# A change to a kernel

A Trainium2 kernel in Tile. Each change is traced through the code before it is run; then its result is given, and at the end why.

## The inputs

From the reference program:

~~~python
D_MODEL = 1024
BATCH = 1
SEQ = 256
DEPTH = 2
N_MIXERS = 2
N_POOL_LAYERS = (DEPTH + 1) // 2
N_MOBA_LAYERS = DEPTH // 2
POOL_WINDOWS = (2, 4, 8, 16)
N_POOL_GROUPS = len(POOL_WINDOWS)
POOL_GROUP = D_MODEL // N_POOL_GROUPS
HEAD_DIM = 64
N_HEADS = D_MODEL // HEAD_DIM
MOBA_BLOCK = 256
MOBA_TOPK = 3
Q_CHUNK = 128
NUM_BUCKETS = 32
MAX_DISTANCE = 1024
D_FF = 4 * D_MODEL
EPS = 1e-6
kernel_name = "hybrid_pool_moba_adaln_block"
_drawn_inputs = setup_inputs
def setup_inputs(seed: int = 0) -> dict:
    key = jax.random.key(seed)
    ks = jax.random.split(key, 16)
    f32 = jnp.float32
    D = D_MODEL
    nrm = lambda k, shape, s: jax.random.normal(k, shape, f32) * s
    return {
        "x": nrm(ks[0], (BATCH, SEQ, D), 1.0),
        "c": nrm(ks[1], (BATCH, D), 1.0),
        "rel_bias": nrm(ks[2], (NUM_BUCKETS, N_HEADS), 0.5),
        "w_mod": nrm(ks[3], (DEPTH, D, 6 * D), 0.5 * D ** -0.5),
        "b_mod": nrm(ks[4], (DEPTH, 6 * D), 0.02),
        "norm_mix": 1.0 + nrm(ks[5], (DEPTH, D), 0.02),
        "norm_mlp": 1.0 + nrm(ks[6], (DEPTH, D), 0.02),
        "w_pool": nrm(ks[7], (N_POOL_LAYERS, N_POOL_GROUPS, POOL_GROUP, POOL_GROUP), POOL_GROUP ** -0.5),
        "pool_scale": 1.0 + nrm(ks[8], (N_POOL_LAYERS, D), 0.05),
        "w_qkv": nrm(ks[9], (N_MOBA_LAYERS, D, 3 * D), D ** -0.5),
        "w_o": nrm(ks[10], (N_MOBA_LAYERS, D, D), D ** -0.5),
        "w_up": nrm(ks[11], (DEPTH, D, D_FF), D ** -0.5),
        "w_down": nrm(ks[12], (DEPTH, D_FF, D), D_FF ** -0.5),
        "norm_final": 1.0 + nrm(ks[13], (D,), 0.02),
    }
def setup_inputs(seed=0):
    import zlib
    import numpy as np
    out = dict(_drawn_inputs(seed))
    spreads = {}
    factors = {'norm_mix': 8.0,
     'norm_mlp': 4.482,
     'pool_scale': 4.186,
     'norm_final': 7.333,
     'rel_bias': 5.39}
    for name, (base, spread) in spreads.items():
        noise = np.random.default_rng([zlib.crc32(name.encode()), seed]).standard_normal(out[name].shape)
        drawn = base * np.exp(spread * noise) if base else spread * noise
        out[name] = __import__('jax').numpy.asarray(drawn.astype(out[name].dtype))
    for name, factor in factors.items():
        out[name] = (out[name] * factor).astype(out[name].dtype)
    return out
~~~

## The kernel

This version passes the check below.

~~~python
from collections import deque
from contextlib import ExitStack
import concourse.bass as bass
import concourse.tile as tile
from concourse import mybir
from concourse._compat import with_exitstack
F32 = mybir.dt.float32
F32R = mybir.dt.float32r
AF = mybir.ActivationFunctionType
ALU = mybir.AluOpType
AX = mybir.AxisListType
PSUM = bass.MemoryType.PSUM
P = 128
S = 256
D = 1024
KD = D // P
FF = 4 * D
KF = FF // P
H = 16
DH = 64
NP = H // 2
WINDOWS = (2, 4, 8, 16)
PAD = 8
EPS = 1e-6
NBUCKET = 32
REV = P - 1 + S
MASKED = -1e30
TPC = 16
HALF = TPC // 2
LO = S + 2
V_BMOD = 0
V_NMIX = V_BMOD + 2 * 6 * KD
V_NMLP = V_NMIX + 2 * KD
V_PSC = V_NMLP + 2 * KD
V_NF = V_PSC + KD
V_C = V_NF + KD
V_RC = V_C + KD
V_ID = V_RC + 4 * 16
V_ALL = V_ID + P
ON_PE = {(0, 0, 0), (0, 0, 1), (0, 4, 1), (0, 4, 2)}
G_UP0, G_UP1, G_QKV, G_WO = 6, 4, 4, 5
def k_major_first(ns, kt, g):
    return [(n, k) for k in range(kt) for n in ns[:g]] + [(n, k) for n in ns[g:] for k in range(kt)]
UP_ORDER = [k_major_first(list(range(KF)), KD, g) for g in (G_UP0, G_UP1)]
DN_ORDER = k_major_first(list(range(KD)), KF, 0)
QKV_SEQ = [(0, 0), (0, 1)]
for _p in range(1, NP):
    QKV_SEQ += [(_p, 0), (_p, 1), (_p - 1, 2)]
QKV_SEQ += [(NP - 1, 2)]
QKV_ORDER = k_major_first([3 * p + j for p, j in QKV_SEQ], KD, G_QKV)
WO_ORDER = k_major_first(list(range(KD)), KD, G_WO)
UP_STEPS = KF * KD // HALF
DN_STEPS = UP_STEPS
QKV_STEPS = 3 * NP * KD // HALF
WO_STEPS = KD * KD // HALF
STEP_DN0 = UP_STEPS
STEP_QKV = STEP_DN0 + DN_STEPS
STEP_WO = STEP_QKV + QKV_STEPS
STEP_UP1 = STEP_WO + WO_STEPS
STEP_DN1 = STEP_UP1 + UP_STEPS
N_STEPS = STEP_DN1 + DN_STEPS
def spread(first, last, n):
    return [first + (last - first) * i // n for i in range(n)]
LATE_MODS = [(i, m, j) for i, m in ((0, 5), (1, 1), (1, 0), (1, 2), (1, 4), (1, 3), (1, 5)) for j in range(4)]
LATE_STEPS = (
    spread(6, STEP_DN0, 14)
    + spread(STEP_DN0, STEP_QKV - 2, 24)
    + spread(STEP_QKV + 7, STEP_WO - 3, 10)
    + spread(STEP_UP1 + 8, STEP_DN1 - 2, 8)
)
AHEAD = 2
RAW_BUFS = 5
def load_order():
    order = []
    for j in range(4):
        order += [("m", 0, 1, j), ("m", 0, 0, j)]
    order.append(("p",))
    order += [("m", 0, 2, j) for j in range(4)]
    for j in range(4):
        order += [("m", 0, 4, j), ("m", 0, 3, j)]
        if j < 3:
            order.append(("w", j))
    late = 0
    for h in range(4, N_STEPS):
        while late < len(LATE_STEPS) and LATE_STEPS[late] <= h:
            if late % 2 == 0:
                order.append(("m",) + LATE_MODS[late // 2])
            late += 1
        if (h + AHEAD) % 2 == 0 and h + AHEAD < N_STEPS:
            order.append(("w", (h + AHEAD) // 2))
    return order
LOADS = load_order()
@with_exitstack
def tile_hybrid_pool_moba(
    ctx: ExitStack,
    tc: tile.TileContext,
    xT: bass.AP,
    c: bass.AP,
    small: bass.AP,
    rel_bias: bass.AP,
    w_mod: bass.AP,
    w_pool: bass.AP,
    w_all: bass.AP,
    onehot: bass.AP,
    out: bass.AP,
):
    nc = tc.nc
    const = ctx.enter_context(tc.tile_pool(name="const", bufs=1))
    raw_p = ctx.enter_context(tc.tile_pool(name="raw", bufs=RAW_BUFS))
    split_p = ctx.enter_context(tc.tile_pool(name="split", bufs=AHEAD + 1))
    xp = ctx.enter_context(tc.tile_pool(name="xp", bufs=1))
    act = ctx.enter_context(tc.tile_pool(name="act", bufs=1))
    tmp = ctx.enter_context(tc.tile_pool(name="tmp", bufs=2))
    dram = ctx.enter_context(tc.tile_pool(name="dram", bufs=1, space=bass.MemoryType.DRAM))
    ps = ctx.enter_context(tc.tile_pool(name="ps", bufs=8, space=PSUM))
    ctx.enter_context(tc.manual_schedule())
    def bank(name):
        return ps.tile([P, 512], F32, tag="ps", name=name)
    def al_tile(shape, name, dt=F32):
        return act.tile(shape, dt, tag="al", bufs=KF, name=name)
    def hl_tile(name):
        return act.tile([P, 2 * S + 4], F32R, tag="hl", bufs=KD, name=name)
    loaded = {}
    n_issued = [0]
    def issue():
        i = n_issued[0]
        if i == len(LOADS):
            return
        n_issued[0] += 1
        key = LOADS[i]
        src = {"m": lambda: w_mod[key[1], key[2] * 4 + key[3]], "p": lambda: w_pool[0], "w": lambda: w_all[key[1]]}
        t = raw_p.tile([P, TPC * P], F32, tag="raw", name="raw_" + "_".join(str(a) for a in key))
        nc.sync.dma_start(t, src[key[0]]())
        loaded[key] = t
    cb = const.tile([P, D], F32, name="cb")
    nc.scalar.dma_start(cb, bass.AP(tensor=c.tensor, offset=c.offset, ap=[[0, P], [1, D]]))
    vec = const.tile([P, V_ALL], F32, name="vec")
    nc.scalar.dma_start(vec, small)
    x = xp.tile([P, KD, S], F32, name="x")
    xs = [x[:, k] for k in range(KD)]
    for i in range(2):
        h = KD // 2
        nc.sync.dma_start(
            x[:, i * h : (i + 1) * h], xT[:, i * h * S : (i + 1) * h * S].rearrange("p (a b) -> p a b", a=h)
        )
    for _ in range(RAW_BUFS):
        issue()
    ident = vec[:, V_ID : V_ID + P]
    rc = vec[:, V_RC : V_RC + 64].rearrange("p (a b) -> p a b", a=4)
    ones = const.tile([P, 1], F32, name="ones")
    nc.vector.memset(ones, 1.0)
    epsc = const.tile([P, 1], F32, name="epsc")
    nc.vector.memset(epsc, EPS)
    warm = const.tile([P, 1], F32, name="warm")
    nc.scalar.activation(warm, ones, AF.Silu)
    cact = const.tile([P, D], F32, name="cact")
    nc.scalar.activation(cact, cb, AF.Silu)
    ccol = const.tile([P, KD], F32, name="ccol")
    nc.scalar.activation(ccol, vec[:, V_C : V_C + KD], AF.Silu)
    junk = cb
    rb = const.tile([NBUCKET, H], F32, name="rb")
    nc.gpsimd.dma_start(rb, rel_bias)
    oh = const.tile([NBUCKET, S], F32, name="oh")
    nc.gpsimd.dma_start(oh, onehot)
    brow = const.tile([H, REV], F32, name="brow")
    nc.gpsimd.memset(brow[:, : P - 1], MASKED)
    ready = deque()
    def split_half(raw, half, name):
        sl = slice(half * HALF * P, (half + 1) * HALF * P)
        hi = split_p.tile([P, HALF * P], F32R, tag="whi", name=f"{name}_hi")
        lo = split_p.tile([P, HALF * P], F32R, tag="wlo", name=f"{name}_lo")
        nc.scalar.copy(hi, raw[:, sl])
        nc.vector.tensor_sub(lo, raw[:, sl], hi.bitcast(F32))
        if half == 1:
            issue()
        return [(hi[:, t * P : (t + 1) * P], lo[:, t * P : (t + 1) * P]) for t in range(HALF)]
    def split(h):
        if h < N_STEPS:
            ready.extend(split_half(loaded["w", h // 2], h % 2, f"w{h}"))
    def mm_wide(b, w, hl, start, stop):
        hi, lo = w
        nc.tensor.matmul(b, hi, hl[:, : 2 * S], start=start, stop=False)
        nc.tensor.matmul(b[:, S:], lo, hl[:, :S], start=False, stop=stop)
    def mm_sum(dst, w, xh, xl, start, stop):
        hi, lo = w
        nc.tensor.matmul(dst, hi, xh, start=start, stop=False)
        nc.tensor.matmul(dst[:, :S], hi, xl, start=False, stop=False)
        nc.tensor.matmul(dst, lo, xh, start=False, stop=stop)
    mods = {(i, m): const.tile([P, KD], F32, name=f"mod{i}_{m}") for i in range(2) for m in range(6)}
    known = set()
    def mod_bias(layer, m, j):
        b0 = V_BMOD + (layer * 6 + m) * KD + 2 * j
        return vec[:, b0 : b0 + 2]
    def mod_dve(key, a):
        layer, m, j = key
        raw = loaded[("m",) + key].rearrange("p (a b) -> p a b", a=2)
        dst = mods[layer, m][:, 2 * j : 2 * j + 2]
        nc.vector.scalar_tensor_tensor(
            junk, raw[:, a], 1.0, cact, op0=ALU.mult, op1=ALU.mult, accum_out=dst[:, a : a + 1]
        )
        if a == 1:
            nc.vector.tensor_add(dst, dst, mod_bias(*key))
            known.add(key)
            issue()
    pm = {}
    def mod_pe(key):
        w = loaded[("m",) + key].rearrange("p (k n) -> p k n", k=KD)
        pm[key] = bank(f"pm{key[0]}_{key[1]}_{key[2]}")
        for a in range(2):
            for k in range(KD):
                nc.tensor.matmul(
                    pm[key][:, a : a + 1], w[:, k, a * P : (a + 1) * P], ccol[:, k : k + 1],
                    start=k == 0, stop=k == KD - 1,
                )
        issue()
    def mod(*key):
        if key in ON_PE:
            layer, m, j = key
            nc.vector.tensor_add(mods[layer, m][:, 2 * j : 2 * j + 2], pm[key][:, :2], mod_bias(*key))
            known.add(key)
            yield
        else:
            for a in range(2):
                mod_dve(key, a)
                yield
    def weave(*streams):
        streams = list(streams)
        while streams:
            for g in list(streams):
                try:
                    next(g)
                except StopIteration:
                    streams.remove(g)
    def gain(layer, m, v0, g, j0=0, j1=KD):
        assert all((layer, m, j) in known for j in range(j0 // 2, j1 // 2))
        v = v0 + layer * KD
        nc.vector.scalar_tensor_tensor(
            g[:, j0:j1], mods[layer, m][:, j0:j1], 1.0, vec[:, v + j0 : v + j1], op0=ALU.add, op1=ALU.mult
        )
    def modv(layer, m):
        assert all((layer, m, j) in known for j in range(4)), (layer, m)
        return mods[layer, m]
    class Rms:
        def __init__(self, name):
            self.name = name
            self.bank = None
            self.sq = {}
            self.acc = None
        def square(self, k):
            if k == 0:
                t = self.acc = xp.tile([P, S], F32, tag="ssq", bufs=1, name=f"{self.name}_acc")
            else:
                t = self.sq[k] = tmp.tile([P, S], F32, tag="sq", bufs=3, name=f"{self.name}_sq{k}")
            nc.scalar.activation(t, xs[k], AF.Square)
        def fold(self, k):
            if k > 0:
                nc.vector.tensor_add(self.acc, self.acc, self.sq.pop(k))
        def sums(self, sq, stop):
            first = self.bank is None
            if first:
                self.bank = bank(f"{self.name}_rms")
            for t in range(2):
                nc.tensor.matmul(
                    self.bank[:, t : t + 1], sq[:, t * P : (t + 1) * P], ones, start=first and t == 0, stop=stop,
                    skip_group_check=True,
                )
        def rstd(self):
            n = self.name
            s = tmp.tile([P, 2], F32, tag="s", name=f"{n}_s")
            nc.scalar.activation(s, self.bank[:, :2], AF.Sqrt, scale=1.0 / D, bias=epsc)
            v = tmp.tile([P, 2], F32, tag="v", name=f"{n}_v")
            nc.vector.tensor_scalar(v, self.bank[:, :2], -0.5 / D, -0.5 * EPS, op0=ALU.mult, op1=ALU.add)
            y = tmp.tile([P, 2], F32, tag="y", name=f"{n}_y")
            nc.vector.reciprocal(y, s)
            q = tmp.tile([P, 2], F32, tag="q", name=f"{n}_q")
            nc.vector.tensor_mul(q, y, y)
            nc.vector.tensor_mul(q, q, v)
            self.r = tmp.tile([P, 2], F32, tag="r", name=f"{n}_r")
            nc.vector.scalar_tensor_tensor(self.r, q, 1.5, y, op0=ALU.add, op1=ALU.mult)
        def spread(self):
            for t in range(2):
                nc.tensor.matmul(
                    self.bank[:, S + t * P : S + (t + 1) * P], self.r[:, t : t + 1].to_broadcast([P, P]), ident,
                    start=True, stop=True,
                )
            return self.bank[:, S : 2 * S]
        def to_sbuf(self):
            R = tmp.tile([P, S], F32, tag="R", name=f"{self.name}_R")
            nc.scalar.copy(R, self.bank[:, S : 2 * S])
            return R
    def scaled(k, R, name):
        t = al_tile([P, S], f"{name}_xr{k}")
        nc.vector.tensor_mul(t, xs[k], R)
        return t
    def modulated(name, k, xr, gs, sh, t):
        h = modulated_hi(name, k, xr, gs, sh, t)
        modulated_lo(h, t)
    def modulated_hi(name, k, xr, gs, sh, t):
        h = tmp.tile([P, S], F32, tag="h", bufs=3, name=f"{name}_h{k}")
        nc.scalar.activation(h, xr, AF.Identity, bias=sh[:, k : k + 1], scale=gs[:, k : k + 1])
        nc.scalar.copy(t[:, :S], h)
        return h
    def modulated_lo(h, t):
        nc.vector.tensor_sub(t[:, S : 2 * S], h, t[:, :S].bitcast(F32))
    def unnormed(name, k, gs):
        t = hl_tile(f"{name}_raw{k}")
        nc.scalar.activation(t[:, :S], xs[k], AF.Copy, scale=gs[:, k : k + 1])
        nc.vector.scalar_tensor_tensor(
            t[:, LO : LO + S], xs[k], gs[:, k : k + 1], t[:, :S].bitcast(F32), op0=ALU.mult, op1=ALU.subtract
        )
        return t
    def shift_columns(t, k, sh):
        nc.scalar.copy(t[:, S : S + 1], sh[:, k : k + 1])
        nc.vector.tensor_sub(t[:, S + 1 : LO], sh[:, k : k + 1], t[:, S : S + 1].bitcast(F32))
    def unnormed_out(b, R, name):
        u = tmp.tile([P, S], F32, tag="u", bufs=6, name=f"{name}_u")
        nc.vector.tensor_mul(u, b[:, :S], R)
        e = tmp.tile([P, 1], F32, tag="b", bufs=4, name=f"{name}_b")
        nc.vector.tensor_reduce(e, b[:, S:LO], axis=AX.X, op=ALU.add)
        return u, e
    def residual(b, k, gate):
        t = tmp.tile([P, S], F32, tag="rt", name="rt")
        nc.scalar.activation(t, b[:, S:], AF.Copy, scale=gate[:, k : k + 1])
        nc.vector.tensor_add(t, t, xs[k])
        nc.vector.scalar_tensor_tensor(xs[k], b[:, :S], gate[:, k : k + 1], t, op0=ALU.mult, op1=ALU.add)
    def residual_sum(src, k, gate):
        nc.vector.scalar_tensor_tensor(xs[k], src, gate[:, k : k + 1], xs[k], op0=ALU.mult, op1=ALU.add)
    rms = Rms("n0")
    sq = [al_tile([P, 2, S], f"n0_sq{i}") for i in range(4)]
    for i in range(4):
        nc.scalar.activation(sq[i], x[:, 2 * i : 2 * i + 2], AF.Square)
    nc.vector.tensor_add(sq[0], sq[0], sq[1])
    nc.vector.tensor_add(sq[2], sq[2], sq[3])
    nc.vector.tensor_add(sq[0], sq[0], sq[2])
    nc.vector.tensor_add(sq[0][:, 0], sq[0][:, 0], sq[0][:, 1])
    rms.sums(sq[0][:, 0], True)
    gs = const.tile([P, KD], F32, name="gs0_1")
    xr = [None] * KD
    pl = {}
    def norm0():
        rms.rstd()
        rms.spread()
        R = rms.to_sbuf()
        yield
        for k in range(KD):
            xr[k] = scaled(k, R, "n0")
    def pad_tile(name, clear):
        t = al_tile([P, 2, PAD + S], name)
        if clear:
            nc.gpsimd.memset(t[:, :, :PAD], 0.0)
        return t
    def mixer_in(g):
        w = WINDOWS[g]
        gain(0, 1, V_NMIX, gs, 2 * g, 2 * g + 2)
        sh = mods[0, 0]
        h = pad_tile(f"ph{g}", True)
        for a in range(2):
            k = 2 * g + a
            nc.scalar.activation(h[:, a, PAD:], xr[k], AF.Identity, bias=sh[:, k : k + 1], scale=gs[:, k : k + 1])
        yield
        cur, step = h, 1
        while step < w:
            nxt = pad_tile(f"win{g}_{step}", 2 * step < w)
            nc.vector.tensor_add(nxt[:, :, PAD:], cur[:, :, PAD:], cur[:, :, PAD - step : PAD + S - step])
            yield
            cur, step = nxt, 2 * step
        pd = al_tile([P, 2, S], f"pd{g}")
        nc.vector.scalar_tensor_tensor(
            pd, cur[:, :, PAD:], 1.0 / w, h[:, :, PAD:], op0=ALU.mult, op1=ALU.subtract
        )
        e = tmp.tile([P, 2, 16], F32, tag="pe", name=f"pe{g}")
        nc.vector.tensor_mul(
            e[:, :, : w - 1], cur[:, :, PAD : PAD + w - 1], rc[:, g : g + 1, : w - 1].to_broadcast([P, 2, w - 1])
        )
        nc.vector.tensor_sub(pd[:, :, : w - 1], e[:, :, : w - 1], h[:, :, PAD : PAD + w - 1])
        ph = al_tile([P, 2, S], f"plh{g}", F32R)
        nc.scalar.copy(ph, pd)
        yield
        pll = al_tile([P, 2, S], f"pll{g}", F32R)
        nc.vector.tensor_sub(pll, pd, ph.bitcast(F32))
        pl[g] = (ph, pll)
    def chain(*streams):
        for g in streams:
            yield from g
    wp = []
    def pool_weights(half):
        wp.extend(split_half(loaded["p",], half, f"wp{half}"))
        yield
    pools = {}
    def pool_products(g):
        b = bank(f"pool{g}")
        for n in range(2):
            for k in range(2):
                mm_sum(b[:, n * S : (n + 1) * S], wp[4 * g + 2 * n + k], pl[g][0][:, k], pl[g][1][:, k], k == 0, k == 1)
        pools[g] = b
    g1 = const.tile([P, KD], F32, name="g1p")
    def pool_out(g):
        cols = slice(2 * g, 2 * g + 2)
        nc.vector.tensor_mul(g1[:, cols], mods[0, 2][:, cols], vec[:, V_PSC + 2 * g : V_PSC + 2 * g + 2])
        for n in range(2):
            k = 2 * g + n
            residual_sum(pools[g][:, n * S : (n + 1) * S], k, g1)
            if k < KD - 1:
                rms.square(k)
            yield
        for n in range(2):
            k = 2 * g + n
            if k < KD - 1:
                rms.fold(k)
                yield
    weave(norm0(), mod(0, 1, 0))
    mod_pe((0, 0, 0))
    weave(mod(0, 1, 1))
    mod_pe((0, 0, 1))
    weave(mod(0, 0, 0))
    weave(mixer_in(0), mod(0, 1, 2))
    weave(mod(0, 0, 2))
    weave(mod(0, 0, 1))
    weave(mixer_in(1), mixer_in(2), mod(0, 1, 3))
    weave(mod(0, 0, 3))
    weave(mixer_in(3), pool_weights(0))
    weave(pool_weights(1), mod(0, 2, 0))
    for g in range(4):
        pool_products(g)
    rms = Rms("n1")
    weave(pool_out(0), mod(0, 2, 1))
    weave(pool_out(1), mod(0, 2, 2))
    weave(pool_out(2), mod(0, 2, 3))
    weave(pool_out(3))
    rms.square(KD - 1)
    rms.sums(rms.acc, False)
    rms.sums(rms.sq.pop(KD - 1), True)
    weave(mod(0, 4, 0))
    rms.rstd()
    rms.spread()
    R1 = rms.to_sbuf()
    hl = [None] * KD
    gs01 = const.tile([P, KD], F32, name="gs0_4")
    def mlp0_in(j):
        xr = [scaled(2 * j + a, R1, "n1") for a in range(2)]
        if j > 0:
            weave(mod(0, 3, j))
            weave(mod(0, 4, j))
        else:
            weave(mod(0, 3, j))
        gain(0, 4, V_NMLP, gs01, 2 * j, 2 * j + 2)
        for a in range(2):
            k = 2 * j + a
            hl[k] = hl_tile(f"h01_{k}")
            modulated("h01", k, xr[a], gs01, mods[0, 3], hl[k])
    now = [0]
    due = {}
    late = [0]
    def later(d, fn):
        due.setdefault(now[0] + d, []).append(fn)
    def late_mods(h):
        while late[0] < len(LATE_STEPS) and LATE_STEPS[late[0]] <= h:
            mod_dve(LATE_MODS[late[0] // 2], late[0] % 2)
            late[0] += 1
    def next_tile():
        t = now[0]
        todo = due.pop(t, [])
        while todo:
            for fn in todo:
                fn()
            todo = due.pop(t, [])
        if t % HALF == 0:
            h = t // HALF
            if h >= 4:
                late_mods(h)
                split(h + AHEAD)
        now[0] += 1
        return ready.popleft()
    def up(layer, hl, R):
        name = f"m{layer}u"
        g = (G_UP0, G_UP1)[layer]
        al = [None] * KF
        banks = {}
        def done(n):
            nm = f"{name}{n}"
            def join():
                b = None
                if R is None:
                    u = tmp.tile([P, S], F32, tag="u", bufs=6, name=f"{nm}_u")
                    nc.scalar.activation(u, banks[n][:, :S], AF.Relu)
                else:
                    u, b = unnormed_out(banks[n], R[0], nm)
                later(1, lambda: square(u, b))
            def square(u, b):
                if R is not None:
                    nc.scalar.activation(u, u, AF.Relu, bias=b)
                if n < g:
                    nc.vector.tensor_mul(u, u, u)
                else:
                    nc.scalar.activation(u, u, AF.Square)
                t = al_tile([P, 2 * S], f"{nm}_al", F32R)
                nc.scalar.copy(t[:, :S], u)
                later(HALF - 1, lambda: low(u, t))
            def low(u, t):
                nc.vector.tensor_sub(t[:, S:], u, t[:, :S].bitcast(F32))
                al[n] = t
            later(HALF * n if n < g else 0, join)
        for n, k in UP_ORDER[layer]:
            w = next_tile()
            if k == 0:
                banks[n] = bank(f"{name}{n}")
            t = hl[k]
            if R is None:
                mm_sum(banks[n][:, :S], w, t[:, :S], t[:, S : 2 * S], k == 0, k == KD - 1)
            else:
                mm_sum(banks[n][:, :LO], w, t[:, :LO], t[:, LO : LO + S], k == 0, k == KD - 1)
            if k == KD - 1:
                done(n)
        return al
    def matmul_out(banks, n, k, w, t, last_k, wide):
        if wide and n < KD - 1:
            mm_wide(banks[n], w, t, k == 0, k == last_k)
        else:
            mm_sum(banks[n][:, :S], w, t[:, :S], t[:, S:], k == 0, k == last_k)
    def tile_out(banks, n, gate, rms, after, wide, wait=0):
        if n < KD - 1:
            def res():
                if wide:
                    residual(banks[n], n, gate())
                else:
                    residual_sum(banks[n][:, :S], n, gate())
                later(2, lambda: (rms.square(n), after(n)))
                later(4, lambda: rms.fold(n))
            later(wait, res)
        else:
            residual_sum(banks[n][:, :S], n, gate())
            after(n)
            rms.square(n)
    def down(layer, al, rms, after):
        name = f"m{layer}d"
        banks = {}
        for n, k in DN_ORDER:
            w = next_tile()
            if k == 0:
                banks[n] = bank(f"{name}{n}")
            matmul_out(banks, n, k, w, al[k], KF - 1, True)
            if k == KF - 1:
                tile_out(banks, n, lambda: modv(layer, 5), rms, after, True)
    def norm_tail(rms, R):
        later(10, lambda: (rms.sums(rms.acc, False), rms.sums(rms.sq.pop(KD - 1), True)))
        later(11, rms.rstd)
        later(20, rms.spread)
        def keep():
            R[0] = rms.to_sbuf()
        later(20, keep)
    mlp0_in(0)
    split(0)
    split(1)
    later(12, lambda: (mod_pe((0, 4, 1)), mlp0_in(1), split(2)))
    later(16, lambda: split(3))
    later(24, lambda: (mod_pe((0, 4, 2)), mlp0_in(2), split(4)))
    later(32, lambda: (split(5), mlp0_in(3)))
    T = []
    def bias_row():
        pb = bank("pb")
        nc.tensor.matmul(pb[:H, :S], rb, oh, start=True, stop=True)
        nc.vector.tensor_copy(brow[:, P - 1 :], pb[:H, :S])
        bd = dram.tile([H, REV], F32, name="bd")
        nc.gpsimd.dma_start(bd, brow)
        def window(p):
            t = act.tile([P, 2, S], F32, tag="T", bufs=NP, name=f"T{p}")
            nc.sync.dma_start(
                t, bass.AP(tensor=bd.tensor, offset=bd.offset + 2 * p * REV, ap=[[1, P], [REV, 2], [1, S]])
            )
            T.append(t)
        for p in range(NP):
            later(32 + 12 * p, lambda p=p: window(p))
    later(100, bias_row)
    al = up(0, hl, None)
    raws = [None] * KD
    gs10 = const.tile([P, KD], F32, name="gs1_1")
    def before_qkv(n):
        if n == 0:
            gain(1, 1, V_NMIX, gs10)
        raws[n] = unnormed("h10", n, gs10)
        for k in range(n if n > KD - 3 else 0 if n == KD - 3 else KD, n + 1):
            shift_columns(raws[k], k, modv(1, 0))
    rms = Rms("n2")
    down(0, al, rms, before_qkv)
    R = [None]
    norm_tail(rms, R)
    class Pair:
        def __init__(self, p):
            self.p = p
            self.qk = None
            self.prob = []
        def dst(self, j):
            p = self.p
            if self.qk is None:
                self.qk = al_tile([P, 2, S], f"qk{p}")
            if j == 2:
                self.vT = tmp.tile([P, S], F32, tag="vT", name=f"vT{p}")
                return self.vT[:, ::-1]
            return self.qk[:, 0] if j == 0 else self.qk[:, 1, ::-1]
        def done(self, j, b):
            u, e = unnormed_out(b, R[0], f"qkv{self.p}_{j}")
            nc.scalar.activation(self.dst(j), u, AF.Identity, bias=e)
            if j == 1:
                later(10, self.scores)
            if j == 2:
                later(10, self.values)
        def scores(self):
            p = self.p
            self.sc = [bank(f"sc{p}_{e}") for e in range(2)]
            for t in range(2):
                n = (t + 1) * P
                for e in range(2):
                    rows = slice(e * DH, (e + 1) * DH)
                    nc.tensor.matmul(
                        self.sc[e][:, t * P : t * P + n], self.qk[rows, 0, t * P : (t + 1) * P],
                        self.qk[rows, 1, S - n :], start=True, stop=True,
                    )
            later(3, self.logits)
        def logits(self):
            p = self.p
            self.mx = []
            for t in range(2):
                n = (t + 1) * P
                L = al_tile([P, 2, n], f"L{p}_{t}")
                for e in range(2):
                    nc.vector.scalar_tensor_tensor(
                        L[:, e], self.sc[e][:, t * P : t * P + n], DH**-0.5, T[p][:, e, :n],
                        op0=ALU.mult, op1=ALU.add,
                    )
                mx = tmp.tile([P, 2], F32, tag="mx", bufs=4, name=f"mx{p}_{t}")
                nc.vector.tensor_reduce(mx, L, axis=AX.X, op=ALU.max, negate=True)
                self.mx.append(mx)
                self.prob.append(L)
            later(5, self.softmax)
        def softmax(self):
            p = self.p
            self.rs = []
            for t in range(2):
                L = self.prob[t]
                sm = tmp.tile([P, 2], F32, tag="sm", bufs=4, name=f"sm{p}_{t}")
                for e in range(2):
                    nc.scalar.activation(
                        L[:, e], L[:, e], AF.Exp, bias=self.mx[t][:, e : e + 1], accum_out=sm[:, e : e + 1]
                    )
                rs = tmp.tile([P, 2], F32, tag="rs", bufs=4, name=f"rs{p}_{t}")
                nc.vector.reciprocal(rs, sm)
                self.rs.append(rs)
            if p == NP - 1:
                nc.scalar.activation(warm, ones, AF.Sqrt)
            later(5, self.normalize)
        def normalize(self):
            for t in range(2):
                for e in range(2):
                    L = self.prob[t][:, e]
                    nc.scalar.activation(L, L, AF.Copy, scale=self.rs[t][:, e : e + 1])
            later(8, self.transposes)
        def transposes(self):
            p = self.p
            self.PT = []
            for e in range(2):
                pt = bank(f"pt{p}_{e}")
                for i, src in enumerate((self.prob[0][:, e, :], self.prob[1][:, e, P:], self.prob[1][:, e, :P])):
                    nc.tensor.transpose(pt[:, i * P : (i + 1) * P], src, ident)
                PT = al_tile([P, 3 * P], f"PT{p}_{e}")
                nc.scalar.copy(PT, pt[:, : 3 * P])
                self.PT.append(PT)
            self.have()
        def values(self):
            p = self.p
            pv = bank(f"pv{p}")
            for t in range(2):
                nc.tensor.transpose(pv[:, t * P : (t + 1) * P], self.vT[:, t * P : (t + 1) * P], ident)
            self.v = tmp.tile([P, 2, P], F32, tag="v2", name=f"v{p}")
            nc.scalar.copy(self.v.rearrange("p a b -> p (a b)"), pv[:, :S])
            self.have()
        def have(self):
            if hasattr(self, "v") and hasattr(self, "PT"):
                later(8, self.outputs)
        def outputs(self):
            p = self.p
            po = bank(f"po{p}")
            for e in range(2):
                cols = slice(e * DH, (e + 1) * DH)
                nc.tensor.matmul(po[cols, :S], self.v[:, 1, cols], self.PT[e][:, :S], start=True, stop=False)
                nc.tensor.matmul(po[cols, P:S], self.v[:, 0, cols], self.PT[e][:, S:], start=False, stop=True)
            def split_o():
                o = al_tile([P, 2 * S], f"ol{p}", F32R)
                nc.scalar.copy(o[:, :S], po[:, :S])
                nc.vector.tensor_sub(o[:, S:], po[:, :S], o[:, :S].bitcast(F32))
                ol[p] = o
            later(3, split_o)
    ol = [None] * NP
    pairs = [Pair(p) for p in range(NP)]
    banks = {}
    for i, (n, k) in enumerate(QKV_ORDER):
        w = next_tile()
        p, j = divmod(n, 3)
        if k == 0:
            banks[n] = bank(f"qkv{p}_{j}")
        t = raws[k]
        mm_sum(banks[n][:, :LO], w, t[:, :LO], t[:, LO : LO + S], k == 0, k == KD - 1)
        if k == KD - 1:
            later(4 * (i % G_QKV) if i < G_QKV * KD else 0, lambda p=p, j=j, b=banks[n]: pairs[p].done(j, b))
    raws = [None] * KD
    gs11 = const.tile([P, KD], F32, name="gs1_4")
    def before_mlp1(n):
        if n == 0:
            gain(1, 4, V_NMLP, gs11)
        raws[n] = unnormed("h11", n, gs11)
        shift_columns(raws[n], n, modv(1, 3))
    rms = Rms("n3")
    banks = {}
    for n, k in WO_ORDER:
        w = next_tile()
        if k == 0:
            banks[n] = bank(f"wo{n}")
        matmul_out(banks, n, k, w, ol[k], KD - 1, False)
        if k == KD - 1:
            tile_out(banks, n, lambda: modv(1, 2), rms, before_mlp1, False, 3 * n if n < G_WO else 0)
    R = [None]
    norm_tail(rms, R)
    al = up(1, raws, R)
    rms = Rms("nf")
    down(1, al, rms, lambda n: None)
    rms.sums(rms.acc, False)
    rms.sums(rms.sq.pop(KD - 1), True)
    rms.rstd()
    pr = rms.spread()
    for k in range(KD):
        y = al_tile([P, S], f"y{k}")
        nc.vector.scalar_tensor_tensor(
            y, xs[k], vec[:, V_NF + k : V_NF + k + 1], pr, op0=ALU.mult, op1=ALU.mult
        )
        nc.sync.dma_start(out[:, k * S : (k + 1) * S], y)
def kernel(x, c, rel_bias, w_mod, b_mod, norm_mix, norm_mlp, w_pool, pool_scale,
           w_qkv, w_o, w_up, w_down, norm_final):
    import numpy as np
    import concourse.bacc as bacc
    from concourse.bass_utils import run_bass_kernel_spmd
    asf = lambda a: np.ascontiguousarray(np.asarray(a))
    def cols(v):
        v = asf(v).reshape(-1, P)
        return v.T
    def chunks(t):
        n = t.shape[0] // TPC
        return asf(t.reshape(n, TPC, P, P).transpose(0, 2, 1, 3).reshape(n, P, TPC * P))
    def tiles(w):
        kt, nt = w.shape[0] // P, w.shape[1] // P
        return w.reshape(kt, P, nt, P).transpose(2, 0, 1, 3)
    x, w_mod, w_pool, w_qkv, w_o, w_up, w_down = (
        asf(a) for a in (x, w_mod, w_pool, w_qkv, w_o, w_up, w_down)
    )
    by_row = w_mod.transpose(0, 2, 1).reshape(2, 24, 2, P, D).transpose(0, 1, 3, 2, 4).reshape(2, 24, P, 2 * D)
    by_col = w_mod.reshape(2, KD, P, 24, 2 * P).transpose(0, 3, 2, 1, 4).reshape(2, 24, P, 2 * D)
    wm = asf(by_row)
    for i, m, j in sorted(ON_PE):
        wm[i, 4 * m + j] = by_col[i, 4 * m + j]
    wp = np.concatenate([tiles(w_pool[0, g]).reshape(-1, P, P) for g in range(4)])
    def ordered(w, order):
        t = tiles(w)
        return chunks(np.stack([t[n, k] for n, k in order]))
    wqkv = w_qkv[0].reshape(D, 3, NP, P).transpose(0, 2, 1, 3).reshape(D, 3 * D)
    w_all = np.concatenate(
        [ordered(w_up[0], UP_ORDER[0]), ordered(w_down[0], DN_ORDER), ordered(wqkv, QKV_ORDER),
         ordered(w_o[0], WO_ORDER), ordered(w_up[1], UP_ORDER[1]), ordered(w_down[1], DN_ORDER)]
    )
    dist = np.arange(S)
    edges = [int(np.ceil(2.0 ** (4 + 3 * j / 8) - 1e-9)) for j in range(16)]
    bucket = np.array([d if d < 16 else 15 + sum(d >= e for e in edges) for d in dist])
    onehot = (bucket[None, :] == np.arange(NBUCKET)[:, None]).astype(np.float32)
    rcount = np.zeros((P, 4, 16), np.float32)
    for g, w in enumerate(WINDOWS):
        rcount[:, g, :] = 1.0 / np.minimum(np.arange(16) + 1, w).astype(np.float32)
    small = np.concatenate(
        [cols(b_mod), cols(norm_mix), cols(norm_mlp), cols(pool_scale), cols(norm_final), cols(c),
         rcount.reshape(P, 64), np.eye(P, dtype=np.float32)],
        axis=1,
    )
    arrays = {
        "xT": asf(x[0].T.reshape(KD, P, S).transpose(1, 0, 2).reshape(P, KD * S)),
        "c": asf(c),
        "small": asf(small),
        "rel_bias": asf(rel_bias),
        "w_mod": wm,
        "w_pool": chunks(wp),
        "w_all": w_all,
        "onehot": onehot,
    }
    nc = bacc.Bacc("TRN2", target_bir_lowering=False, num_devices=1)
    args = [
        nc.dram_tensor(f"in_{n}", a.shape, mybir.dt.from_np(a.dtype), kind="ExternalInput").ap()
        for n, a in arrays.items()
    ]
    o = nc.dram_tensor("out_0", (P, KD * S), F32, kind="ExternalOutput").ap()
    with tile.TileContext(nc) as tc:
        tile_hybrid_pool_moba(tc, *args, o)
    r = run_bass_kernel_spmd(nc, [{f"in_{n}": a for n, a in arrays.items()}], core_ids=[0])
    got = r.results[0]["out_0"]
    return asf(got.reshape(P, KD, S).transpose(1, 0, 2).reshape(D, S).T.reshape(1, S, D))
~~~

## The check

Each version is built for the chip and then run in the instruction-level simulator with its race detector on. The run must end, and the outputs must be finite and agree with the reference within bounds. A version can fail by a data race, a semaphore race, a deadlock, NaN or inf, wrong values, a read of memory that it has not written, or a refusal by the build. The simulator fills memory that was never written with NaN and refuses most reads of bytes that still belong to an earlier tile. Tile gives a tile its slot at its first write; tiles of one tag take their slots in the order in which the code first writes them, while other ready work may be reordered; a deadlock over slots is found when the kernel is built.

## Change 1, to the kernel above

~~~diff
--- before.py
+++ after.py
@@ -38,7 +38,7 @@
 V_ID = V_RC + 4 * 16
 V_ALL = V_ID + P
 ON_PE = {(0, 0, 0), (0, 0, 1), (0, 4, 1), (0, 4, 2)}
-G_UP0, G_UP1, G_QKV, G_WO = 6, 4, 4, 5
+G_UP0, G_UP1, G_QKV, G_WO = 6, 4, 4, 3
 def k_major_first(ns, kt, g):
     return [(n, k) for k in range(kt) for n in ns[:g]] + [(n, k) for n in ns[g:] for k in range(kt)]
 UP_ORDER = [k_major_first(list(range(KF)), KD, g) for g in (G_UP0, G_UP1)]
@@ -68,7 +68,7 @@
     + spread(STEP_QKV + 7, STEP_WO - 3, 10)
     + spread(STEP_UP1 + 8, STEP_DN1 - 2, 8)
 )
-AHEAD = 2
+AHEAD = 3
 RAW_BUFS = 5
 def load_order():
     order = []
@@ -78,15 +78,14 @@
     order += [("m", 0, 2, j) for j in range(4)]
     for j in range(4):
         order += [("m", 0, 4, j), ("m", 0, 3, j)]
-        if j < 3:
-            order.append(("w", j))
+        order.append(("w", j))
     late = 0
     for h in range(4, N_STEPS):
         while late < len(LATE_STEPS) and LATE_STEPS[late] <= h:
             if late % 2 == 0:
                 order.append(("m",) + LATE_MODS[late // 2])
             late += 1
-        if (h + AHEAD) % 2 == 0 and h + AHEAD < N_STEPS:
+        if h + AHEAD > 6 and (h + AHEAD) % 2 == 0 and h + AHEAD < N_STEPS:
             order.append(("w", (h + AHEAD) // 2))
     return order
 LOADS = load_order()
@@ -132,8 +131,9 @@
         t = raw_p.tile([P, TPC * P], F32, tag="raw", name="raw_" + "_".join(str(a) for a in key))
         nc.sync.dma_start(t, src[key[0]]())
         loaded[key] = t
-    cb = const.tile([P, D], F32, name="cb")
-    nc.scalar.dma_start(cb, bass.AP(tensor=c.tensor, offset=c.offset, ap=[[0, P], [1, D]]))
+    cb = [act.tile([P, D // 2], F32, tag="T", bufs=NP, name=f"cb{i}") for i in range(2)]
+    for i in range(2):
+        nc.scalar.dma_start(cb[i], bass.AP(tensor=c.tensor, offset=c.offset + i * D // 2, ap=[[0, P], [1, D // 2]]))
     vec = const.tile([P, V_ALL], F32, name="vec")
     nc.scalar.dma_start(vec, small)
     x = xp.tile([P, KD, S], F32, name="x")
@@ -154,10 +154,10 @@
     warm = const.tile([P, 1], F32, name="warm")
     nc.scalar.activation(warm, ones, AF.Silu)
     cact = const.tile([P, D], F32, name="cact")
-    nc.scalar.activation(cact, cb, AF.Silu)
+    for i in range(2):
+        nc.scalar.activation(cact[:, i * D // 2 : (i + 1) * D // 2], cb[i], AF.Silu)
     ccol = const.tile([P, KD], F32, name="ccol")
     nc.scalar.activation(ccol, vec[:, V_C : V_C + KD], AF.Silu)
-    junk = cb
     rb = const.tile([NBUCKET, H], F32, name="rb")
     nc.gpsimd.dma_start(rb, rel_bias)
     oh = const.tile([NBUCKET, S], F32, name="oh")
@@ -196,7 +196,7 @@
         raw = loaded[("m",) + key].rearrange("p (a b) -> p a b", a=2)
         dst = mods[layer, m][:, 2 * j : 2 * j + 2]
         nc.vector.scalar_tensor_tensor(
-            junk, raw[:, a], 1.0, cact, op0=ALU.mult, op1=ALU.mult, accum_out=dst[:, a : a + 1]
+            raw[:, a], raw[:, a], 1.0, cact, op0=ALU.mult, op1=ALU.mult, accum_out=dst[:, a : a + 1]
         )
         if a == 1:
             nc.vector.tensor_add(dst, dst, mod_bias(*key))
@@ -296,7 +296,7 @@
         h = modulated_hi(name, k, xr, gs, sh, t)
         modulated_lo(h, t)
     def modulated_hi(name, k, xr, gs, sh, t):
-        h = tmp.tile([P, S], F32, tag="h", bufs=3, name=f"{name}_h{k}")
+        h = tmp.tile([P, S], F32, tag="h", bufs=2, name=f"{name}_h{k}")
         nc.scalar.activation(h, xr, AF.Identity, bias=sh[:, k : k + 1], scale=gs[:, k : k + 1])
         nc.scalar.copy(t[:, :S], h)
         return h
@@ -313,7 +313,7 @@
         nc.scalar.copy(t[:, S : S + 1], sh[:, k : k + 1])
         nc.vector.tensor_sub(t[:, S + 1 : LO], sh[:, k : k + 1], t[:, S : S + 1].bitcast(F32))
     def unnormed_out(b, R, name):
-        u = tmp.tile([P, S], F32, tag="u", bufs=6, name=f"{name}_u")
+        u = tmp.tile([P, S], F32, tag="u", bufs=5, name=f"{name}_u")
         nc.vector.tensor_mul(u, b[:, :S], R)
         e = tmp.tile([P, 1], F32, tag="b", bufs=4, name=f"{name}_b")
         nc.vector.tensor_reduce(e, b[:, S:LO], axis=AX.X, op=ALU.add)
@@ -481,7 +481,7 @@
             def join():
                 b = None
                 if R is None:
-                    u = tmp.tile([P, S], F32, tag="u", bufs=6, name=f"{nm}_u")
+                    u = tmp.tile([P, S], F32, tag="u", bufs=5, name=f"{nm}_u")
                     nc.scalar.activation(u, banks[n][:, :S], AF.Relu)
                 else:
                     u, b = unnormed_out(banks[n], R[0], nm)
@@ -554,7 +554,8 @@
     later(12, lambda: (mod_pe((0, 4, 1)), mlp0_in(1), split(2)))
     later(16, lambda: split(3))
     later(24, lambda: (mod_pe((0, 4, 2)), mlp0_in(2), split(4)))
-    later(32, lambda: (split(5), mlp0_in(3)))
+    later(28, lambda: split(5))
+    later(32, lambda: (mlp0_in(3), split(6)))
     T = []
     def bias_row():
         pb = bank("pb")
@@ -588,7 +589,7 @@
         def __init__(self, p):
             self.p = p
             self.qk = None
-            self.prob = []
+            self.mx, self.sm, self.rs, self.PT, self.v = {}, {}, {}, {}, None
         def dst(self, j):
             p = self.p
             if self.qk is None:
@@ -601,9 +602,9 @@
             u, e = unnormed_out(b, R[0], f"qkv{self.p}_{j}")
             nc.scalar.activation(self.dst(j), u, AF.Identity, bias=e)
             if j == 1:
-                later(10, self.scores)
+                later(8, self.scores)
             if j == 2:
-                later(10, self.values)
+                later(8, self.values)
         def scores(self):
             p = self.p
             self.sc = [bank(f"sc{p}_{e}") for e in range(2)]
@@ -615,55 +616,45 @@
                         self.sc[e][:, t * P : t * P + n], self.qk[rows, 0, t * P : (t + 1) * P],
                         self.qk[rows, 1, S - n :], start=True, stop=True,
                     )
-            later(3, self.logits)
-        def logits(self):
+            self.prob = [al_tile([P, 2, (t + 1) * P], f"L{p}_{t}") for t in range(2)]
+            for i, (t, e) in enumerate(((0, 0), (0, 1), (1, 0), (1, 1))):
+                later(2 + i, lambda t=t, e=e: self.logits(t, e))
+                later(7 + i, lambda t=t, e=e: self.exp(t, e))
+                later(12 + i, lambda t=t, e=e: self.normalize(t, e))
+            later(18, lambda: self.transposes(0))
+            later(19, lambda: self.transposes(1))
+        def logits(self, t, e):
+            n = (t + 1) * P
+            L = self.prob[t]
+            nc.vector.scalar_tensor_tensor(
+                L[:, e], self.sc[e][:, t * P : t * P + n], DH**-0.5, T[self.p][:, e, :n], op0=ALU.mult, op1=ALU.add
+            )
+            if e == 1:
+                self.mx[t] = tmp.tile([P, 2], F32, tag="mx", bufs=4, name=f"mx{self.p}_{t}")
+                nc.vector.tensor_reduce(self.mx[t], L, axis=AX.X, op=ALU.max, negate=True)
+        def exp(self, t, e):
+            L = self.prob[t]
+            if e == 0:
+                self.sm[t] = tmp.tile([P, 2], F32, tag="sm", bufs=4, name=f"sm{self.p}_{t}")
+            nc.scalar.activation(
+                L[:, e], L[:, e], AF.Exp, bias=self.mx[t][:, e : e + 1], accum_out=self.sm[t][:, e : e + 1]
+            )
+            if e == 1:
+                self.rs[t] = tmp.tile([P, 2], F32, tag="rs", bufs=4, name=f"rs{self.p}_{t}")
+                nc.vector.reciprocal(self.rs[t], self.sm[t])
+            if self.p == NP - 1 and t + e == 2:
+                nc.scalar.activation(warm, ones, AF.Sqrt)
+        def normalize(self, t, e):
+            L = self.prob[t][:, e]
+            nc.scalar.activation(L, L, AF.Copy, scale=self.rs[t][:, e : e + 1])
+        def transposes(self, e):
             p = self.p
-            self.mx = []
-            for t in range(2):
-                n = (t + 1) * P
-                L = al_tile([P, 2, n], f"L{p}_{t}")
-                for e in range(2):
-                    nc.vector.scalar_tensor_tensor(
-                        L[:, e], self.sc[e][:, t * P : t * P + n], DH**-0.5, T[p][:, e, :n],
-                        op0=ALU.mult, op1=ALU.add,
-                    )
-                mx = tmp.tile([P, 2], F32, tag="mx", bufs=4, name=f"mx{p}_{t}")
-                nc.vector.tensor_reduce(mx, L, axis=AX.X, op=ALU.max, negate=True)
-                self.mx.append(mx)
-                self.prob.append(L)
-            later(5, self.softmax)
-        def softmax(self):
-            p = self.p
-            self.rs = []
-            for t in range(2):
-                L = self.prob[t]
-                sm = tmp.tile([P, 2], F32, tag="sm", bufs=4, name=f"sm{p}_{t}")
-                for e in range(2):
-                    nc.scalar.activation(
-                        L[:, e], L[:, e], AF.Exp, bias=self.mx[t][:, e : e + 1], accum_out=sm[:, e : e + 1]
-                    )
-                rs = tmp.tile([P, 2], F32, tag="rs", bufs=4, name=f"rs{p}_{t}")
-                nc.vector.reciprocal(rs, sm)
-                self.rs.append(rs)
-            if p == NP - 1:
-                nc.scalar.activation(warm, ones, AF.Sqrt)
-            later(5, self.normalize)
-        def normalize(self):
-            for t in range(2):
-                for e in range(2):
-                    L = self.prob[t][:, e]
-                    nc.scalar.activation(L, L, AF.Copy, scale=self.rs[t][:, e : e + 1])
-            later(8, self.transposes)
-        def transposes(self):
-            p = self.p
-            self.PT = []
-            for e in range(2):
-                pt = bank(f"pt{p}_{e}")
-                for i, src in enumerate((self.prob[0][:, e, :], self.prob[1][:, e, P:], self.prob[1][:, e, :P])):
-                    nc.tensor.transpose(pt[:, i * P : (i + 1) * P], src, ident)
-                PT = al_tile([P, 3 * P], f"PT{p}_{e}")
-                nc.scalar.copy(PT, pt[:, : 3 * P])
-                self.PT.append(PT)
+            pt = bank(f"pt{p}_{e}")
+            for i, src in enumerate((self.prob[0][:, e, :], self.prob[1][:, e, P:], self.prob[1][:, e, :P])):
+                nc.tensor.transpose(pt[:, i * P : (i + 1) * P], src, ident)
+            PT = al_tile([P, 3 * P], f"PT{p}_{e}")
+            later(1, lambda: nc.scalar.copy(PT, pt[:, : 3 * P]))
+            self.PT[e] = PT
             self.have()
         def values(self):
             p = self.p
@@ -671,11 +662,11 @@
             for t in range(2):
                 nc.tensor.transpose(pv[:, t * P : (t + 1) * P], self.vT[:, t * P : (t + 1) * P], ident)
             self.v = tmp.tile([P, 2, P], F32, tag="v2", name=f"v{p}")
-            nc.scalar.copy(self.v.rearrange("p a b -> p (a b)"), pv[:, :S])
+            later(1, lambda: nc.scalar.copy(self.v.rearrange("p a b -> p (a b)"), pv[:, :S]))
             self.have()
         def have(self):
-            if hasattr(self, "v") and hasattr(self, "PT"):
-                later(8, self.outputs)
+            if self.v is not None and len(self.PT) == 2:
+                later(7 if self.p < NP - 1 else 5, self.outputs)
         def outputs(self):
             p = self.p
             po = bank(f"po{p}")
@@ -686,9 +677,11 @@
             def split_o():
                 o = al_tile([P, 2 * S], f"ol{p}", F32R)
                 nc.scalar.copy(o[:, :S], po[:, :S])
-                nc.vector.tensor_sub(o[:, S:], po[:, :S], o[:, :S].bitcast(F32))
-                ol[p] = o
-            later(3, split_o)
+                def low():
+                    nc.vector.tensor_sub(o[:, S:], po[:, :S], o[:, :S].bitcast(F32))
+                    ol[p] = o
+                later(1, low)
+            later(2, split_o)
     ol = [None] * NP
     pairs = [Pair(p) for p in range(NP)]
     banks = {}
~~~

### Trace

1. Hunks in order.
 - `G_WO` 5→3: WO k-major group, `WO_ORDER`, host packing.
 - `AHEAD` 2→3: `split_p` has 4 slots in each of `whi` and `wlo`.
 - `load_order`: w3 moves to the initial list; later w loads are filtered.
 - `cb` becomes two [128,512] tiles of tag `T` (8 slots); `cact` is written in two halves.
 - `junk` goes; `mod_dve` writes `raw[:, a]` in place.
 - Tag `h` 3→2, tag `u` 6→5.
 - Splits: `split(5)` at 28, `split(6)` at 32.
 - `Pair` is recut into per-(t,e) stages with new delays; the copies of `pt` and `pv` and the low part of `ol` come one tile later.

2. Loads. The initial order is eight m, p (8), four m, then (0,4,0) 13, (0,3,0) 14, w0 15, 16, 17, w1 18, 19, 20, w2 21, 22, 23, w3 24. In the loop, h=4 gives 7 (odd), and h=5 gives 8, so w4. No index is duplicated or skipped, and the last is h+3 = N_STEPS-2. Is every key issued before its use? Issued = 5 + completions. At t=12, items 0..15 are complete, then 16 and 17, so 23 are issued and w1 (18) is present. At t=32 items up to 21 are complete, so 22, 23 and 24 are present. Later, a w is appended at odd h, split first at that h and finished at h+1; a late m straddles two steps. At most about two older items are open, under the window of five. Closed by `order.append(("w", j))` and the late list preceding w at the same h, as in `next_tile`.

3. Split slots. Splits 0,1 come at the start, 2 at t=12, 3 at 16, 4 at 24, 5 at 28, 6 at 32 (due list), then 7 at 32 through `split(h + AHEAD)` with h=4. The sequence is unbroken. Does split(7) find a slot? Splits 4, 5 and 6 are live; split 3 is tiles 24..31, whose matmuls are already in the code. In a middle trip t=8h, the live ones are h, h+1, h+2 and the new one is h+3: four slots. Near the end `if h < N_STEPS` stops it. `ready` never empties: at t=31 it still holds splits 4 and 5 beyond the current one.

4. `cb` in tag `T`. 512×4 = 2048 B, equal to [2,256]. The ten tiles share eight slots; T6 and T7 take slots whose last reader is the `cact` Silu, long finished and tracked. Source offsets are 0 and 512 of 1024; `cact` halves 0:512 and 512:1024 cover it. No later read of `cb` remains, since `junk` was its only other use.

5. In-place `raw[:, a]`. Output and in0 are the same elements in the same order, and half a=1 is untouched by a=0. Nobody reads the raw tile of a non-`ON_PE` key afterwards. The next DMA into the slot is issued after a=1 and must follow the Vector write, which is an access of the tile. Legal: SBUF fp32 operands.

6. SBUF total, bytes per partition, with 32 B padding. const: vec 1376, three scalars 96, cact 4096, ccol 32, rb 64, oh 1024, brow 1536, mods 384, five gains 160 = 8768. raw 40960. split 4×2×4096 = 32768. xp 8192+1024 = 9216. al: the largest tile is the pad tile 2×264×4 = 2112, ×32 = 67584. hl 2080×8 = 16640. T 16384. tmp: sq 3072, s/v/y/q/r 320, R 2048, h 2048, u 5120, b 128, rt 2048, vT 2048, mx/sm/rs 384, pe 256, v2 2048 = 19520. The sum is 211840. The Trainium skill's SBUF page gives about 208 KiB usable after the descriptor scratch, 212992 B. It fits with about 1,000 B to spare: tight, and the exact allocator limit is not printed.

7. `h` with two and `u` with five slots. In `modulated`, h is written, copied and subtracted before the next h. In `up`, u lives 8 tiles (1+7). For layer 0 the group joins come at about 43, 52, 61, 70, 79, 88 and the stream from n=6 at 56, 64, 72 and so on. About two per stream are live in code order at worst, below five.

8. Pair timing, with QKV tile 0 as origin. Done times: bank 0 at 29, bank 1 at 34, then 39 and 44; (0,2) at 40, (2,0) 48, (2,1) 56, (1,2) 64, (2,2) 88. Pair 0: scores 42, logits 44..47, exp 49..52, normalize 54..57, transposes 60 and 61. `mx[0]` is made at 45 before exp(0,0) at 49; `mx[1]` at 47 before 51. `rs[0]` at 50 before 54; `rs[1]` at 52 before 56. Transposes follow the last normalize at 57. All hold for every pair, since the offsets are fixed.

9. Are `PT` and `v` read before their delayed copy? The copies come at +1, and `outputs` at least 5 tiles after `have`. For pair 0: copies 61, 62 and 49, outputs 68. `have` fires once, because only the last of values and transposes(1) meets both conditions. The lambdas capture per-call locals `PT`, `pt`, `pv`.

10. PSUM banks, eight. At 42: bank 3 (to 44), (2,0), two sc, so 4. At 70–71: one qkv, two pt of pair 1, po of pair 0, so 4. Steady period 24: scores at phase 16–21, transposes 10–12, values 0–1, po 7–10; at most about four to five. In the `pt` overlap, transposes(1) runs before the copy of pt0, which costs two banks, counted. Collisions between the readers of `po` are ordered by Tile's same-bank tracking.

11. End of QKV with `G_WO`=3. Is `ol[7]` set in Python before k=7? (7,1) is done at 176, scores 184, transposes 202/203; (7,2) done at 192, values 200. `have` succeeds at 203, outputs 208 (delay 5), split_o 210, low 211. WO k=7 begins at 192+21 = 213. `next_tile` drains 211 before then: two tiles of slack. `ol[6]`: values 192, outputs 199, low 202; k=6 begins at 210. The special delay of 5 matters: 7 would give 213, drained in that same tile.
 Banks there: wo 3 + two pt, or pv + po6, so 5.

12. WO tail. Residuals at relative 22, 26, 30, then n=3 at 32; squares 24, 28, 32, 34; folds 26, 30, 34, 36. Tag `sq` has three slots and the fold order stays ascending. `gain(1, 4, …)` needs late indices 32..39 and `modv(1,3)` 40..47; all lie before STEP_WO-3, so the asserts hold. `R` is rebound only after WO, past pair 7's `done` at 192.

13. al slots: eight `ol` plus six or so per open pair stay under 32; releases precede `up(1)` needs as WO finishes. mx/sm/rs have four slots; pairs 0 and 1 overlap with two each at most.

14. Weighing. Every ordering, key and slot question closed. The riskiest access is the read of `ol[7]` at tile 213, closed by `later(7 if self.p < NP - 1 else 5, self.outputs)` with the low at 211. The remaining doubt is the roughly 1,000 B of SBUF margin, which would surface as a build refusal. The forecast is that the version passes.

Verdict before the run: it passes the check (chance of passing: 83 in 100).

### Result

The version passed the check.

## Why change 1 passed

A near version read memory that it had not written, or went out of bounds:

~~~text
RuntimeError: Attempt to read data for sbuf tensor ol7_4101 (id: 670) accessed memory that's potentially conflicting with
  - m0u17_al_1289 (line 119, id: 244)
  - PT2_1_3228 (line 119, id: 525)
~~~

From that version to this one:

~~~diff
--- before.py
+++ after.py
@@ -667,5 +667,5 @@
         def have(self):
             if self.v is not None and len(self.PT) == 2:
-                later(7, self.outputs)
+                later(7 if self.p < NP - 1 else 5, self.outputs)
         def outputs(self):
             p = self.p
@@ -678,6 +678,8 @@
                 o = al_tile([P, 2 * S], f"ol{p}", F32R)
                 nc.scalar.copy(o[:, :S], po[:, :S])
-                later(2, lambda: nc.vector.tensor_sub(o[:, S:], po[:, :S], o[:, :S].bitcast(F32)))
-                ol[p] = o
+                def low():
+                    nc.vector.tensor_sub(o[:, S:], po[:, :S], o[:, :S].bitcast(F32))
+                    ol[p] = o
+                later(1, low)
             later(2, split_o)
     ol = [None] * NP
~~~

A tight place is `ol[7]`. With `G_WO` at 3, the first WO product with k=7 comes at tile 192+21 = 213, counted from the first QKV tile, and `mm_sum` reads both halves of `ol[7]`. Pair 7's `transposes(1)` runs at 203, so `later(7 if self.p < NP - 1 else 5, self.outputs)` puts `outputs` at 208, `split_o` at 210 and `low` at 211. `low` writes `o[:, S:]` and only then sets `ol[p] = o`.

In the near version the delay was 7: `outputs` 210, `split_o` 212 with `ol[p] = o` already set there, and the subtraction by `later(2, ...)` at 214. Tile 213 thus found a tile whose low half was traced only afterwards. The message says a read of `ol7` met bytes of `m0u17_al` and `PT2_1`, the slot's earlier tiles; the reading matmul is likely the one at 213, since the message does not name it.

The rule is from the code and the message: a consumer traced before the writer gets no dependency on it, and the simulator refuses most reads of bytes that still belong to an earlier tile.

In the kernel before the change, `G_WO` of 5 put k=7 at 192+35 = 227, against `split_o` at 218, which wrote both halves at once.

On a chip. No chip run of this version is shown, and a pass in the simulator leaves that open.

The trace in hindsight. The forecast was right. Step 11 decided it: 203, 208, 210, 211 against 213 recount correctly. One clause there is false as to correctness, "The special delay of 5 matters"; the count beside it, "7 would give 213, drained in that same tile", is right and shows why. `next_tile` runs the work due at 213 before it returns the weights, and `ol[k]` is read after that, so with the nested `low` a delay of 7 would still write both halves first (not run). Either printed hunk alone suffices by count: delay 5 with the old `later(2, ...)` gives 212 (not run). The near version needed both 7 and the old order to reach 214. The result settles step 14's doubt: the build accepted the space, which step 6 sums to 211840 bytes.

To carry over. When a change shortens a k-major group or staggers a producer into delayed pieces, count the tile at which the last piece is written and the tile of its first reader, and check that the last piece is traced before that reader.
